# Layered transformer forward pass with memory, sparse, latent and differential attention

A Trainium2 kernel in Tile, and a series of changes to it. Each change is traced through the code, then its result is given.

The kernel runs 512 tokens of width 1024 through several mixer and MLP layers, using operands split into a high and a low `float32r` part so that a product is built from several matmuls. `dense_a` and `dense_b` stream weights through the `raw`, `wh` and `wl` tags and accumulate in PSUM banks of the tags `S`, `T`, `F` and `O`, two banks each. Activations for the matmuls lie transposed in `r16` tiles, of which there are six, and softmax rows lie in five `w4` tiles. `pipeline` interleaves the stages of the attention units by lags and adds `extras` and `fills` at given steps. Tile orders every read and write from the code order and gives a tile its slot at its first write.

## The inputs

The reference program's inputs, by name, type and shape:

~~~text
x: float32 [1, 512, 1024]
mem: float32 [1, 256, 1024]
mix_norm: float32 [2, 1024]
a_w_in: float32 [1, 1024, 2560]
a_conv_w: float32 [1, 3, 768]
b_w_in: float32 [1, 1024, 1060]
b_q_gain: float32 [1, 64]
kv_norm: float32 [1024]
w_kv_shared: float32 [1024, 768]
k_gain: float32 [3, 64]
cmp_pos: float32 [2, 32, 64]
cmp_w1: float32 [2, 2048, 256]
cmp_w2: float32 [2, 256, 64]
rel_bias: float32 [32, 12]
mem_norm: float32 [1024]
mem_w_kv: float32 [2, 1024, 512]
mem_q_gain: float32 [2, 64]
mem_k_gain: float32 [2, 64]
w_out: float32 [2, 1024, 1024]
mlp_norm: float32 [2, 1024]
w_up: float32 [2, 1024, 4096]
w_down: float32 [2, 4096, 1024]
positions_2: int32 [1, 512]
ln_mix_g_2: float32 [2, 1024]
ln_mix_b_2: float32 [2, 1024]
mla_w_dq_2: float32 [1, 1024, 384]
mla_q_norm_2: float32 [1, 384]
mla_w_uq_2: float32 [1, 384, 1536]
mla_w_dkv_2: float32 [1, 1024, 320]
mla_kv_norm_2: float32 [1, 256]
mla_w_ukv_2: float32 [1, 256, 2048]
mla_w_o_2: float32 [1, 1024, 1024]
diff_w_qkv_2: float32 [1, 1024, 3072]
diff_lambda_q1_2: float32 [1, 64]
diff_lambda_k1_2: float32 [1, 64]
diff_lambda_q2_2: float32 [1, 64]
diff_lambda_k2_2: float32 [1, 64]
diff_subln_2: float32 [1, 128]
diff_w_o_2: float32 [1, 1024, 1024]
ln_ffn_g_2: float32 [2, 1024]
ln_ffn_b_2: float32 [2, 1024]
ffn_w_up_2: float32 [2, 1024, 4096]
ffn_w_down_2: float32 [2, 4096, 1024]
~~~

## The kernel

This version passes the check below. Parts that the changes do not touch are left out, as marked.

~~~python
import math
from contextlib import ExitStack
import numpy as np
import concourse.bass as bass
import concourse.tile as tile
from concourse import mybir
from concourse._compat import with_exitstack
FT = mybir.dt.float32
FR = mybir.dt.float32r
I32 = mybir.dt.int32
AF = mybir.ActivationFunctionType
OP = mybir.AluOpType
AX = mybir.AxisListType
PSUM = bass.MemoryType.PSUM
DRAM = bass.MemoryType.DRAM
P = 128
S = 512
D = 1024
NEG = -1e30
ALPHA = 4.0 ** 0.25
LAMBDA_INIT = 0.8 - 0.6 * math.exp(-0.3)
TWO_PI = 2.0 * math.pi
MAGIC = 12582912.0
NH = 12
MT = 4
@with_exitstack
def model_kernel(ctx: ExitStack, tc: tile.TileContext, I, out, tap=lambda *a: None, stop=0):
    nc = tc.nc
    cst = ctx.enter_context(tc.tile_pool(name="cst", bufs=1))
    strm = ctx.enter_context(tc.tile_pool(name="strm", bufs=3))
    prs = ctx.enter_context(tc.tile_pool(name="prs", bufs=6))
    big = ctx.enter_context(tc.tile_pool(name="big", bufs=6))
    wrk = ctx.enter_context(tc.tile_pool(name="wrk", bufs=5))
    sml = ctx.enter_context(tc.tile_pool(name="sml", bufs=22))
    psp = ctx.enter_context(tc.tile_pool(name="psp", bufs=3, space=PSUM))
    drm = ctx.enter_context(tc.tile_pool(name="drm", bufs=1, space=DRAM))
    def dram(src, off, dims):
        return bass.AP(tensor=src.tensor, offset=src.offset + off, ap=dims)
    def w4(name="w4"):
        return wrk.tile([P, 1024], FT, name=name, tag="w4")
    def small(w, name="st"):
        t = sml.tile([P, 12], FT, name=name, tag="st")
        return t[:, :w]
    def pair(name="pr"):
        h = prs.tile([P, 1024], FR, name=name + "h", tag="wh")
        l = prs.tile([P, 1024], FR, name=name + "l", tag="wl")
        return h, l
    rot = {"S": 0, "T": 0, "on": True}
    def bank(tag, name):
        return psp.tile([P, 512], FT, name=name, tag=tag, bufs=2)
    def turn(kind, name):
        n = rot[kind]
        rot[kind] = n + 1
        return bank("F" if rot["on"] and n % 3 == 2 else kind, name)
    def bankS(name="ps"):
        return turn("S", name)
    def bankT(name="pt"):
        return turn("T", name)
    def bankF(name="pf"):
        return bank("F", name)
    def bankB(name="po"):
        return bank("O", name)
    def bankST(name="pp"):
        return bankS(name + "s"), bankT(name + "t")
    def order(later, earlier):
        tc.add_manual_dep(
            later.ins, earlier.ins.name,
            mybir.DependencyInfo(mybir.DependencyClass.NoSync, mybir.DependencyReason.DATA),
            reason="bank order")
    def mm(o, a, b, start, stop):
        return nc.tensor.matmul(o, a, b, start=start, stop=stop, skip_group_check=True)
# ... lines 72 to 78 left out
    ident = cst.tile([P, P], FT, name="ident")
# ... lines 80 to 82 left out
    mhalf = cst.tile([P, 16], FT, name="mhalf")
# ... lines 84 to 86 left out
    x = cst.tile([P, MT, D], FT, name="x")
    def r16(name, dtype=FR):
        return big.tile([P, 4096], dtype, name=name, tag="r16")
    def new_xT(name="xT"):
        return tuple(r16(name + c).rearrange("p (k n) -> p k n", k=8) for c in "hl")
    def bcast_row(src, off, n, name="gb"):
        t = wrk.tile([P, 1024], FT, name=name, tag="gb", bufs=2)
# ... lines 94 to 102 left out
    def wraw(segs):
        raw = strm.tile([P, 1024], FT, name="raw", tag="raw")
# ... lines 105 to 111 left out
    def wload(segs, ncols, gain=None):
# ... lines 113 to 119 left out
        return h, l
    def wcols(src, ld, k, c0, n, base=0):
        return wload([(0, (n,), dram(src, base + k * P * ld + c0, [[ld, P], [1, n]]))], n)
    def wblk(src, ld, k0, nk, c0, n, base=0):
        h, l = wload([(0, (nk, n), dram(src, base + k0 * P * ld + c0, [[ld, P], [P * ld, nk], [1, n]]))], nk * n)
        return (h[:, :nk * n].rearrange("p (k n) -> p k n", k=nk),
                l[:, :nk * n].rearrange("p (k n) -> p k n", k=nk))
    def wblk_segs(src, ld, k0, nk, c0, n, base=0):
        return [(0, (nk, n), dram(src, base + k0 * P * ld + c0, [[ld, P], [P * ld, nk], [1, n]]))]
    def dense_a(nK, lhs, weights, chunks, evac, tail=4, ntok=MT, late=None, ahead=3, hook=None):
        nch = len(chunks)
        dst = {}
        def alloc(t):
            if t in dst:
                return
            if nch == 2:
                if t == 0:
                    rot["S"] = rot["T"] = 0
                dst[t] = list(bankST("acc")) if t < 3 else [bankB("acc"), bankB("acc")]
            else:
                dst[t] = [bankT("acc") if t % 2 else bankS("acc")]
        W = {}
        def step(k, t, cs=range(nch)):
            alloc(t)
            wh, wl = W[k]
            lh, ll = lhs(k, t)
            for a, b, st, sp in ((lh, wh, k == 0, False), (lh, wl, False, False), (ll, wh, False, k == nK - 1)):
                for c in cs:
                    c0, c1 = chunks[c]
                    mm(dst[t][c][:, :c1 - c0], a, b[:, c0:c1], st, sp)
        head = max(0, nK - tail)
        k0 = 0
        if late is not None:
            k0 = min(ahead, nK)
            for k in range(k0):
                W[k] = weights(k)
            for t in range(ntok):
                if t == 2:
                    late()
                for k in range(k0):
                    step(k, t)
        for k in range(k0, head):
            W[k] = weights(k)
            for t in range(ntok):
                step(k, t)
        k0 = max(k0, head)
        for k in range(k0, nK):
            W[k] = weights(k)
        if hook:
            hook()
        for t in range(ntok):
            if nch == 2 and t == ntok - 1:
                for c in range(2):
                    for k in range(k0, nK):
                        step(k, t, (c,))
            else:
                for k in range(k0, nK):
                    step(k, t)
            evac(t, [dst[t][c][:, :c1 - c0] for c, (c0, c1) in enumerate(chunks)])
    def dense_b(xh, xl, nK, nU, weights, late, early, pre=None):
        def part_first(ps, its, a, b):
            firsts = []
            for p in range(3):
                for k in range(nK):
                    w, xx = its[k // 4][p // 2], (xh, xl, xh)[p]
                    for m in range(2):
                        i = mm(ps[m][:, a:b], w[:, k % 4, m * P:(m + 1) * P], xx[:, k, a:b],
                               p == 0 and k == 0, p == 2 and k == nK - 1)
                        if p == 0 and k == 0:
                            firsts.append(i)
            return firsts
        def part(ps, its, a, b, after):
            firsts = []
            for m in range(2):
                for k in range(nK):
                    wh, wl = its[k // 4]
                    ch = wh[:, k % 4, m * P:(m + 1) * P]
                    cl = wl[:, k % 4, m * P:(m + 1) * P]
                    i = mm(ps[m][:, a:b], ch, xh[:, k, a:b], k == 0 and a == 0, False)
                    if k == 0:
                        if after:
                            order(i, after[m])
                        firsts.append(i)
                    mm(ps[m][:, a:b], ch, xl[:, k, a:b], False, False)
                    mm(ps[m][:, a:b], cl, xh[:, k, a:b], False, k == nK - 1)
            return firsts
        W = dict(pre or {})
        def load(u):
            if u < nU and u not in W:
                W[u] = [weights(u, k0) for k0 in range(0, nK, 4)]
        st = []
        for u in range(2):
            load(u)
            ps = bankST("pu")
            if pre and u in pre:
                st.append((ps, part_first(ps, W[u], 0, 256)))
            else:
                st.append((ps, part(ps, W[u], 0, 256, None)))
        late()
        for u, (ps, f) in enumerate(st):
            part(ps, W[u], 256, 512, f)
            if u == 1 and early:
                load(2)
            yield ps
        for u in range(2, nU):
            load(u)
            ps = bankST("pu")
            part(ps, W[u], 0, 512, None)
            if early:
                load(u + 1)
            yield ps
    def to_xT(xT, t, src, late=False):
        ts_ = slice(t * P, (t + 1) * P)
        for a, ps in enumerate((bankB("xt"), bankB("xt")) if late else bankST("xt")):
            for k in range(4):
                c0 = (4 * a + k) * P
                nc.tensor.transpose(ps[:, k * P:(k + 1) * P], src[:, c0:c0 + P], ident)
            ks_ = slice(4 * a, 4 * a + 4)
            split(xT[0][:, ks_, ts_], xT[1][:, ks_, ts_], ps.rearrange("p (k n) -> p k n", k=4))
    def rms_rstd(src, n=D, eps=1e-6):
        sq = w4("sq")
        ss = small(1, "ss")
        nc.scalar.activation(sq[:, :n], src, AF.Square, accum_out=ss)
        return rstd_of(ss, 1, n, eps)
    def rms_norm(src, gb):
# ... lines 245 to 265 left out
    def layer_norm(t, ps, gb, bb, alpha=ALPHA, dst=None):
# ... lines 267 to 278 left out
        for c in (slice(0, 512), slice(512, D)) if dst is not None else (slice(0, D),):
            nc.vector.scalar_tensor_tensor(xt[:, c], xg[:, c], r, bb[:, c], op0=OP.mult, op1=OP.add)
            if dst is not None:
                nc.sync.dma_start(dst[:, c], xt[:, c])
    def head_norm(dst, src, nh, eps=1e-6, np_=P):
        sq = w4("hsq")[:np_]
        nc.scalar.activation(sq[:, :nh * 64], src, AF.Square)
        ss = small(nh, "hss")[:np_]
        nc.vector.reduce_sum(ss, sq[:, :nh * 64].rearrange("p (h d) -> p h d", d=64), axis=AX.X)
        r = rstd_of(ss, nh, 64, eps)
        nc.vector.tensor_tensor(dst.rearrange("p (h d) -> p h d", d=64),
                                src.rearrange("p (h d) -> p h d", d=64),
                                r[:, :, None].to_broadcast([np_, nh, 64]), op=OP.mult)
# ... lines 292 to 302 left out
    G = cst.tile([P, P], FT, name="G")
    def params():
        rows = cst.tile([P, P], FT, name="rows", tag="rows")
# ... lines 306 to 324 left out
    def gcol(key, i=0, p0=0, p1=P):
        return G[p0:p1, r0[key] + i:r0[key] + i + 1]
    def stack(dst0, dst1, T, key):
        for dst, p0 in ((dst0, 0), (dst1, 64)):
            g_in = gcol(key, 0, p0, p0 + 64) if key else None
            g_lo = gcol(key, 0, 0, 64) if key else None
            src = T[p0:p0 + 64]
            if key:
                nc.scalar.activation(dst[0:64], src, AF.Copy, scale=g_in)
                nc.vector.scalar_tensor_tensor(dst[64:128], src, g_lo, dst[0:64].bitcast(FT),
                                               op0=OP.mult, op1=OP.subtract)
            else:
                nc.scalar.activation(dst[0:64], src, AF.Copy)
                nc.vector.tensor_sub(dst[64:128], src, dst[0:64].bitcast(FT))
    def pipeline(units, lags, extras=None, fills=None, started=0):
        extras, fills = extras or {}, fills or {}
        end = len(units) + max(lags)
        assert max(list(extras) + list(fills) + [0]) < end
        for s in range(min(list(extras) + [0]), end):
            for e in extras.get(s, ()):
                e()
            for i, lag in enumerate(lags):
                if (started if i == 0 else 0) <= s - lag < len(units):
                    units[s - lag][i]()
            for e in fills.get(s, ()):
                e()
    def soft_half(half, scores, bias, scale):
        sp = [bankS("sp"), bankS("sp")]
        z = w4("z").rearrange("p (b n) -> p b n", b=2)
        mx, sm, rc = small(2, "mx"), small(2, "sm"), small(2, "rc")
        for b in range(2):
            i = 2 * half + b
            scores(sp[b][:, :max(256, (i + 1) * P)], i)
        for b in range(2):
            i = 2 * half + b
            nq = (i + 1) * P
            nc.vector.tensor_tensor_reduce(out=z[:, b, :nq], in0=sp[b][:, :nq], in1=bias(i),
                                           scale=-scale, scalar=3e38, op0=OP.add, op1=OP.min,
                                           accum_out=mx[:, b:b + 1])
            nc.scalar.activation(z[:, b, :nq], z[:, b, :nq], AF.Exp, scale=-1.0, bias=mx[:, b:b + 1],
                                 accum_out=sm[:, b:b + 1])
        nc.vector.reciprocal(rc, sm)
        return z, rc
# ... lines 368 to 372 left out
    def mask_of(i):
        return cmask[:, 384 - i * P:512]
    def scale_half(half, z, rc, sc=(1.0, 1.0)):
        for b in range(2):
            nq = (2 * half + b + 1) * P
            nc.gpsimd.tensor_scalar(z[:, b, :nq], z[:, b, :nq], rc[:, b:b + 1], sc[b], op0=OP.mult, op1=OP.mult)
    def probs_T(half, z):
# ... lines 380 to 383 left out
        for a in range(half + 1):
            T = bankT("pT")
# ... lines 386 to 397 left out
        return tile_of
    def av(o, vs, pt, nkt, first=True, last=True):
        for kt in range(nkt):
            vh, vl = vs(kt)
# ... lines 402 to 404 left out
            mm(o, vl, ph, False, last and kt == nkt - 1)
    def av_stack(o, vs, pt, nkt, first=True, last=True):
        for kt in range(nkt):
            ph, pl = pt(kt)
            mm(o, vs(kt), ph, first and kt == 0, False)
            mm(o, vs(kt), pl, False, last and kt == nkt - 1)
    def unstack(h, l, o, tmp):
        nc.scalar.activation(tmp, o[64:128], AF.Copy)
        nc.vector.tensor_add(tmp, o[0:64], tmp)
        nc.scalar.activation(h, tmp, AF.Copy)
        nc.gpsimd.tensor_tensor(l, tmp, h.bitcast(FT), op=OP.subtract)
# ... lines 416 to 421 left out
    def mem_kv(L, mT):
        ks, v = pair("mkv")
        ks = ks.rearrange("p (h n) -> p h n", h=4)
        v = v.rearrange("p (t h s d) -> p t h s d", t=2, h=4, s=2)
        its = {}
        def weights(k):
            if k % 2 == 0:
                its[k // 2] = wblk(I["mem_w_kv"], 512, k, 2, 0, 512, base=L * D * 512)
            h, l = its[k // 2]
            return h[:, k % 2, :], l[:, k % 2, :]
        kn = w4("kn").rearrange("p (t n) -> p t n", t=2)
        def evac(t, ps):
            head_norm(kn[:, t, :256], ps[0][:, :256], 4)
            split(v[:, t, :, 0, :], v[:, t, :, 1, :], ps[0][:, 256:].rearrange("p (h d) -> p h d", h=4))
        dense_a(8, lambda k, t: (mT[0][:, k, t * P:(t + 1) * P], mT[1][:, k, t * P:(t + 1) * P]),
                weights, [(0, 512)], evac, ntok=2)
        def finish():
            T = bankB("mkT").rearrange("p (a n) -> p a n", a=2)
            for t in range(2):
                for a in range(2):
                    nc.tensor.transpose(T[:, a, t * P:(t + 1) * P], kn[:, t, a * P:(a + 1) * P], ident)
            kv = ks.rearrange("p (a b) n -> p a b n", b=2)
            stack(kv[:, :, 0, :], kv[:, :, 1, :], T, f"mkg{L}")
            return ks, v
        return finish
    def mem_attention(L, qm, ks, v, oT):
        qs = []
        for a in range(2):
            T = bankB("mqT"), bankB("mqT")
            dup_T(T, dup_heads(qm[:, :, a * P:(a + 1) * P]))
            h, l = pair("mq")
            h, l = (v.rearrange("p (b n) -> p b n", b=2) for v in (h, l))
            for b in range(2):
                split(h[:, b, :], l[:, b, :], T[b], gcol(f"mqg{L}"))
            qs.append((h, l))
        units = []
        for i in range(0, MT, 2):
            for a in range(2):
                st = {}
                def first(i=i, a=a, st=st):
                    qh, ql = qs[a]
                    mx, sm, rc = small(4, "mmx"), small(4, "msm"), small(4, "mrc")
                    z = w4("mz").rearrange("p (a n) -> p a n", a=4)
                    for b in range(2):
                        sp = bankS("ms").rearrange("p (i n) -> p i n", i=2)
                        prev = None
                        for d in range(2):
                            qc = slice((i + d) * P, (i + d + 1) * P)
                            m1 = mm(sp[:, d, :], qh[:, b, qc], ks[:, 2 * a + b, :], d == 0, False)
                            if prev is not None:
                                order(m1, prev)
                            prev = mm(sp[:, d, :], ql[:, b, qc], ks[:, 2 * a + b, :], False, d == 1)
                        nc.vector.tensor_reduce(mx[:, 2 * b:2 * b + 2], sp, axis=AX.X, op=OP.max, negate=True)
                        for d in range(2):
                            c = 2 * b + d
                            nc.scalar.activation(z[:, c, :], sp[:, d, :], AF.Exp, bias=mx[:, c:c + 1],
                                                 accum_out=sm[:, c:c + 1])
                    nc.vector.reciprocal(rc, sm)
                    for d in range(4):
                        nc.gpsimd.tensor_scalar(z[:, d, :], z[:, d, :], rc[:, d:d + 1], 1.0, op0=OP.mult, op1=OP.mult)
                    st["z"] = z
                def second(i=i, a=a, st=st):
                    c0 = i * P
                    h, l = pair("mpt")
                    for b in range(2):
                        T = bankT("mT")
                        for kt in range(2):
                            for d in range(2):
                                o = kt * 256 + d * P
                                nc.tensor.transpose(T[:, o:o + P], st["z"][:, 2 * b + d, kt * P:(kt + 1) * P], ident)
                        split(h[:, b * 512:(b + 1) * 512], l[:, b * 512:(b + 1) * 512], T)
                    h, l = (v.rearrange("p (b k n) -> p b k n", b=2, k=2) for v in (h, l))
                    for b in range(2):
                        ob = bankB("mo")[:, :256]
                        av_stack(ob, lambda kt: v[:, kt, 2 * a + b].rearrange("p s d -> p (s d)"), lambda kt: (h[:, b, kt], l[:, b, kt]), 2)
                        p0 = slice(b * 64, b * 64 + 64)
                        unstack(oT[0][p0, 6 + a, c0:c0 + 256], oT[1][p0, 6 + a, c0:c0 + 256], ob, st["z"][p0, b, :])
                units.append((first, second))
        return units
    def xT_lhs(xT):
        return lambda k, t: (xT[0][:, k, t * P:(t + 1) * P], xT[1][:, k, t * P:(t + 1) * P])
    def wrounds(src, ld, c0, n, key=None):
        its = {}
        nk = 1024 // n
        def weights(k):
            b = k // nk
            if b not in its:
                m = min(nk, 8 - b * nk)
                its[b] = wload([(0, (m, n), dram(src, b * nk * P * ld + c0, [[ld, P], [P * ld, m], [1, n]]))], m * n,
                               [gcol(key, b * nk + a) for a in range(m)] if key else None)
            h, l = its[b]
            a = (k % nk) * n
            return h[:, a:a + n], l[:, a:a + n]
        return weights
    def mem_q(xT, weights, hook=None):
        qm = w4("qm").rearrange("p (t n) -> p t n", t=MT)
        dense_a(8, xT_lhs(xT), weights, [(0, 256)], tail=8,
                evac=lambda t, ps: head_norm(qm[:, t, :], ps[0], 4), hook=hook)
        return qm
    C2 = [(0, 512), (512, 1024)]
    def w_out(src, base, oT, after, ks=range(8)):
        lhs = xT_lhs(oT)
        dense_a(len(ks), lambda k, t: lhs(ks[k], t), lambda k: wcols(src, D, ks[k], 0, D, base=base), C2, after)
    def w_out_part(src, base, oT, ks, alpha=None):
        lhs = xT_lhs(oT)
        todo = []
        W = {}
# ... lines 529 to 553 left out
        return todo
    def seven(buf, k0, src, base, first, alpha):
        a11, a12, a21, a22 = (buf[:, 4 * k:4 * k + 4, 256 * t:256 * t + 256] for t, k in ((0, 0), (0, 1), (1, 0), (1, 1)))
        slots = [r16("rw", FT).rearrange("p (s k n) -> p s k n", s=4, k=2) for _ in range(2)]
# ... lines 558 to 561 left out
        def load(b, kh, nh):
            for i in range(2):
                nc.sync.dma_start(b[i], dram(src, base + (k0 + 4 * kh + 2 * i) * P * D + nh * 512,
                                             [[D, P], [P * D, 2], [1, 512]]))
# ... lines 566 to 615 left out
        def loads():
            load(b11, 0, 0)
            load(b12, 0, 1)
        return loads, [product("A", b11, a11, lambda: load(b22, 1, 1), True, 0, 0),
                       product("B", b11, "s", op5, True, 1, 1),
                       product("A", b11, "s", op6, False, 0, 1),
                       product("B", b22, "s", op3, False, 0, 1),
                       product("A", b12, "s3", op7, False, 1, 1),
                       product("B", b21, a12, None, True, 0, 0),
                       product("A", b21, a22, lambda: minus(b21, b21, b11), False, 1, 0)]
    def mlp(L, box, w_up, w_down, after, hook=None, tail=3, alpha=None):
        xT = box["xT"]
        wd = L * 4096 * D
        ups = dense_b(xT[0], xT[1], 8, 16,
                      lambda u, k0: wblk(w_up, 4096, k0, 4, u * 256, 256, base=L * D * 4096), box["late"], True)
        rot["on"] = False
        todo = []
        last = []
        r2 = None
        for u in range(16):
            if u % 4 == 0:
# ... lines 637 to 639 left out
                r2 = r16("r2", FT).rearrange("p (k n) -> p k n", k=8)
            ps = next(ups)
            rr = w4("rr").rearrange("p (a n) -> p a n", a=2)
            for m in range(2):
                nc.scalar.activation(rr[:, m, :], ps[m], AF.Relu)
                nc.vector.scalar_tensor_tensor(r2[:, (2 * u) % 8 + m, :], ps[m], 0.0, rr[:, m, :],
                                               op0=OP.max, op1=OP.mult)
            for _ in range(2 if u % 4 < 3 else 1):
                if todo:
                    operands, products, evacuation = todo.pop(0)
                    operands()
                    for e in last:
# ... lines 652 to 654 left out
        for e in last:
            e()
        rot["on"] = True
        rs = {}
        def lhs(k, t):
            if k not in rs:
                h, l = pair("r")
                h, l = (v.rearrange("p (a n) -> p a n", a=2) for v in (h, l))
                split(h, l, r2[:, k:k + 2, :])
                rs[k], rs[k + 1] = (h[:, 0], l[:, 0]), (h[:, 1], l[:, 1])
            return rs[k][0][:, t * P:(t + 1) * P], rs[k][1][:, t * P:(t + 1) * P]
        dense_a(8, lhs, lambda k: wcols(w_down, D, 24 + k, 0, D, base=wd), C2, after, tail=tail, hook=hook)
    rope_tab = {}
    def rotary():
        rt = w4("rt")
        posi, posf, invf = rt[:, 480:484].bitcast(I32), rt[:, 484:488], rt[:, 488:528]
        nc.sync.dma_start(posi, dram(I["positions_2"], 0, [[1, P], [P, MT]]))
# ... lines 672 to 690 left out
        tabs = cst.tile([P, 576], FT, name="tabs", tag="vk")
# ... lines 692 to 702 left out
    def rope(dst, src, t, nh, nf, key):
# ... lines 704 to 714 left out
        nc.vector.tensor_tensor(dst[:, :, :2 * nf], a, b, op=OP.add)
    def a_segs(u, k0):
        return wblk_segs(I["a_w_in"], 2560, k0, 4, (768, 1536, 0)[u % 3] + u // 3 * 256, 256)
    def halves(t):
# ... lines 719 to 728 left out
    cbias = cst.tile([P, NH * 56], FT, name="cbias", tag="bias").rearrange("p (h m) -> p h m", h=NH)
    gd = drm.tile([NH, 640], FT, name="gd")
# ... lines 731 to 789 left out
    def tables():
        pc = bankB("cb")
        for m in range(31):
            o = 640 + 16 * (30 - m)
            nc.tensor.transpose(pc[:, m * NH:(m + 1) * NH], gs[:, o:o + P], ident[0:NH, 0:NH])
        nc.vector.tensor_copy(cbias[:, :, 0:31].rearrange("p h m -> p m h"),
                              pc[:, :31 * NH].rearrange("p (m h) -> p m h", h=NH))
    pre = {u: [halves(prw[2 * u + a]) for a in range(2)] for u in range(2)}
    oT = new_xT("oT")
    zu = dense_b(xT[0], xT[1], 8, 9,
                 lambda u, k0: wblk(I["a_w_in"], 2560, k0, 4, (768, 1536, 0)[u % 3] + u // 3 * 256, 256),
                 lambda: [to_xT(xT, t, xl[t], True) for t in (2, 3)], True, pre)
    m0 = {}
    def side(n):
        if n == 0:
            m0["m"] = mem_norms()
        if n == 1:
            mT = r16("mT").rearrange("p (s k n) -> p s k n", s=2, k=8)
            m0["T"] = mT[:, 0], mT[:, 1]
            for t in range(2):
                to_xT(m0["T"], t, m0["m"][t])
            m0["q"] = mem_q(xT, wrounds(I["a_w_in"], 2560, 2304, 256))
        if n == 2:
            m0["kv"] = mem_kv(0, m0["T"])
        if n == 3:
            m0["u"] = mem_attention(0, m0["q"], *m0["kv"](), oT)
            m0["u"][0][0]()
        if 4 <= n <= 6:
            m0["u"][n - 3][0]()
            m0["u"][n - 4][1]()
        if n == 6:
            m0["kv1"] = mem_kv(1, m0["T"])
        if n == 7:
            m0["u"][3][1]()
            m0["kv1"] = m0["kv1"]()
            tables()
    for j in range(3):
        pc = next(zu)
        if j == 0:
            params()
        cs = w4("cs").rearrange("p (a n) -> p a n", a=2)
        for m in range(2):
            nc.scalar.activation(cs[:, m, :], pc[m], AF.Copy)
        side(3 * j)
        pu = next(zu)
        for m in range(2):
            nc.vector.tensor_tensor(cs[:, m, :], pu[m], cs[:, m, :], op=OP.mult)
# ... lines 837 to 864 left out
    def load_cw():
        cw.extend(r16("cw" + c).rearrange("p (k n) -> p k n", n=256) for c in "hl")
        for k in range(0, 16, 4):
            raw = strm.tile([P, 1024], FT, name="raw", tag="raw").rearrange("p (k n) -> p k n", k=4)
# ... lines 869 to 879 left out
    vk = cst.tile([P, 576], FR, name="vk", tag="vk")
# ... lines 881 to 895 left out
    def stack_keys(b):
        T = bankB("kT"), bankB("kT")
        dup_T(T, dup_heads(kvt[:, :, 256 + b * P:256 + (b + 1) * P]))
        for g in range(2):
            split(kd[:, b, g, 0, :], kd[:, b, g, 1, :], T[g], gcol(f"kg{b + 1}"))
    def compress(b):
# ... lines 902 to 942 left out
        T = bankB("hT")
# ... lines 944 to 946 left out
        if b == 0:
# ... lines 948 to 954 left out
            T = bankB("kcT")
# ... lines 956 to 978 left out
    extras = {}
    def at(step, fn):
        extras.setdefault(step, []).append(fn)
    nq = [kvn[:, 2176:3712], None]
    for n_, u in enumerate((4, 5, 0, 1, 2, 3)):
        g = u // 3
        pu = {}
        def prep1(u=u, g=g, pu=pu, n_=n_):
# ... lines 987 to 989 left out
            T = bankT("qT")
# ... lines 991 to 995 left out
            strip = wrk.tile([P, 2, S], FT, name="strip", tag="gb", bufs=2)
# ... lines 997 to 1035 left out
        def prep3(u=u, pu=pu):
            z = pu["z"]
            T = bankT("cT")
# ... lines 1039 to 1047 left out
        for j in range(2):
            for half in range(2):
                pts = {}
                for b in range(2):
                    st = {}
                    def first(u=u, g=g, j=j, half=half, b=b, st=st, pu=pu):
                        def scores(o, i):
                            nn = o.shape[-1]
                            for s in range(2):
                                mm(o, pu["q"][:, j, i * P:(i + 1) * P], kd[:, b, g, s, :nn], s == 0, s == 1)
                        z, rc = soft_half(half, scores, lambda i: falling(pu["strip"][:, j, :nkeys(i)]), 1.0)
                        hcol = (2 * u + j) * 3 + 1 + b
                        scale_half(half, z, rc, [gates[:, 2 * half + a, hcol:hcol + 1] for a in range(2)])
                        st["z"] = z
                    def turned(half=half, st=st):
                        st["pt"] = probs_T(half, st["z"])
                    def second(u=u, g=g, j=j, half=half, b=b, st=st, pu=pu, pts=pts):
                        pt = st["pt"]
                        if b == 0:
                            pts["o"] = bankB("no")[:, :256]
                        ob = pts["o"]
                        av_stack(ob, lambda kt: vv[:, kt, b, g].rearrange("p s d -> p (s d)"), pt, 2 * half + 2,
                                 first=b == 0, last=False)
                        if b == 1:
                            c0 = half * 256
                            mm(ob, vcs[:, g, j].rearrange("p s d -> p (s d)"), pu["pc"][:, c0:c0 + 256], False, True)
                            p0 = slice(j * 64, j * 64 + 64)
                            unstack(*(o[p0, u, c0:c0 + 256].rearrange("p (t n) -> p t n", t=2) for o in oT),
                                    ob.rearrange("p (t n) -> p t n", t=2),
                                    qt[p0, 2 * half:2 * half + 2, u * P:(u + 1) * P])
                    units.append((first, turned, second))
    rnd = [wrounds(I["w_kv_shared"], 768, 0, 512, "kvn"), wrounds(I["w_kv_shared"], 768, 512, 256, "kvn"),
           wrounds(I["b_w_in"], 1060, 804, 256, "mixn"), wrounds(I["b_w_in"], 1060, 512, 292, "mixn"),
           *(wrounds(I["b_w_in"], 1060, c * 256, 256, "mixn") for c in range(2))]
    def rnd_pre(n, ks=(0, 2)):
        return lambda: [rnd[n](k) for k in ks]
    dense_a(8, xT_lhs(xT), rnd[0], [(0, 512)], evac_kv(256, 0), late=box2["late"], ahead=4, hook=rnd_pre(1))
    dense_a(8, xT_lhs(xT), rnd[1], [(0, 256)], evac_kv(0, 1), tail=8, hook=rnd_pre(2))
    next(c0_)
    next(c1_)
    qm = mem_q(xT, rnd[2], rnd_pre(3, (0, 3)))
    next(c0_)
    kd = r16("kd").rearrange("p (b g s n) -> p b g s n", b=2, g=2, s=2)
    qtv = r16("qt", FT)
    qt = qtv[:, :MT * 768].rearrange("p (t n) -> p t n", t=MT)
    gates = qtv[:, 3072:3216].rearrange("p (t n) -> p t n", t=MT)
    stack_keys(0)
    dense_a(8, xT_lhs(xT), rnd[3], [(0, 292)], evac_q2)
    next(c1_)
    for e in extras.pop(-5):
        e()
    next(c0_)
    rnd_pre(4, (0, 4))()
    next(c1_)
    next(c0_)
    next(c1_)
    units[0][0]()
    stack_keys(1)
    dense_a(8, xT_lhs(xT), rnd[4], [(0, 256)], lambda t, ps: head_norm(qt[:, t, 0:256], ps[0], 4))
    for e in extras.pop(-3):
        e()
    rnd_pre(5, (0, 4))()
    dense_a(8, xT_lhs(xT), rnd[5], [(0, 256)], lambda t, ps: head_norm(qt[:, t, 256:512], ps[0], 4))
    oT = new_xT("oT")
    tap("qt", qt)
    tap("gates", gates)
    tap("vcs", vcs.bitcast(FT))
    tap("cbias", cbias)
    mu = []
    at(1, lambda: mu.extend(mem_attention(1, qm, *m0["kv1"], oT)))
    for n in range(4):
        at(2 * n + 3, lambda n=n: mu[n][0]())
        at(3 * n + 5, lambda n=n: mu[n][1]())
    fills = {}
    for n, e in enumerate(w_out_part(I["w_out"], D * D, oT, (4, 5, 6, 7))):
        fills[18 + 4 * n] = [e]
    at(50, lambda: rot.update(on=False))
    pipeline(units, (0, 2, 3), extras, fills, 1)
    rot["on"] = True
    tap("oT1h", oT[0].bitcast(FT))
    tap("oT1l", oT[1].bitcast(FT))
    after, box = next_xT(res_norm(bcast_row(I["mlp_norm"], D, D)))
    w_out(I["w_out"], D * D, oT, after, range(4))
    tap("x2", x)
# ... lines 1132 to 1141 left out
    def ln_rows(kind, L):
        return (bcast_row(I[f"ln_{kind}_g_2"], L * D, D), bcast_row(I[f"ln_{kind}_b_2"], L * D, D))
    def ln_next(rows_, alpha=ALPHA):
        def norm(t, ps):
            layer_norm(t, ps, *rows_, alpha)
            return x[:, t, :]
        return next_xT(norm)
    cmask = cst.tile([P, NH * 56], FT, name="cmask", tag="bias")[:, :512]
# ... lines 1150 to 1199 left out
        def evac(t, ps):
            rope(qr[:, t, :].rearrange("p (h d) -> p h d", d=64), ps[0].rearrange("p (h d) -> p h d", d=64),
                 t, 4, 32, "mla")
# ... lines 1203 to 1205 left out
    for hp in range(4):
# ... lines 1207 to 1217 left out
        def queries(hp=hp, gp=gp):
            T = bankT("qpT")
# ... lines 1220 to 1226 left out
        for hh in range(2):
# ... lines 1228 to 1245 left out
            for half in range(2):
                st = {}
                def first(hp=hp, hh=hh, half=half, st=st, ph=ph, gp=gp):
                    (qkh, qkl), qp = ph["qk"], gp["qp"]
                    def scores(o, i):
                        nn = o.shape[-1]
                        qs_ = slice(i * P, (i + 1) * P)
                        mm(o, qkh[:, qs_], qkh[:, 512:512 + nn], True, False)
                        mm(o, qkh[:, qs_], qkl[:, 512:512 + nn], False, False)
                        mm(o, qkl[:, qs_], qkh[:, 512:512 + nn], False, False)
                        mm(o, qp[:, hh, qs_], kps[:, 0, :nn], False, False)
                        mm(o, qp[:, hh, qs_], kps[:, 1, :nn], False, True)
                    z, rc = soft_half(half, scores, mask_of, 192.0 ** -0.5)
                    scale_half(half, z, rc)
                    st["z"] = z
                def turned(half=half, st=st):
                    st["pt"] = probs_T(half, st["z"])
                def second(h=h, hh=hh, half=half, st=st, gp=gp):
                    pt = st["pt"]
                    ob = bankB("lo")[:, :256]
                    v = gp["v"]
                    hc = slice(hh * P, (hh + 1) * P)
                    av(ob, lambda kt: (v[:, 0, kt, hc], v[:, 1, kt, hc]), pt, 2 * half + 2)
                    c0 = half * 256
                    split(oT[0][:, h, c0:c0 + 256], oT[1][:, h, c0:c0 + 256], ob)
# ... lines 1271 to 1295 left out
    nlam = cst.tile([P, 1], FT, name="nlam")
    nc.vector.tensor_tensor(nlam, lp[:, 1:2], lp[:, 0:1], op=OP.subtract)
    nc.vector.tensor_scalar(nlam, nlam, -LAMBDA_INIT, None, op0=OP.add)
    ones = cst.tile([P, P], FT, name="ones", tag="rows")
# ... lines 1300 to 1305 left out
    def diff_round(r, bank):
        c = slice(r % 2 * 2048, r % 2 * 2048 + 2048)
        qk = dqk[:, c].rearrange("p (a t n) -> p a t n", a=2, t=MT)
        v = dvv[:, c].rearrange("p (s t n) -> p s t n", s=2, t=MT)
        todo = []
        for part in range(3):
            for t in range(MT):
                def unit(part=part, t=t):
                    n = 3 * r + part
                    if t == 0:
                        diff_w(n, 0)
                        diff_w(n, 1)
                    if t == 2:
                        diff_w(n + 1, 0)
                    if t == 9:
                        diff_w(n + 1, 1)
                    ps = bank(t)[:, :256]
                    ts_ = slice(t * P, (t + 1) * P)
                    for k in range(8):
                        wh, wl = (w[:, k % 4, :] for w in dw[n, k // 4])
                        mm(ps, xT[0][:, k, ts_], wh, k == 0, False)
                        mm(ps, xT[0][:, k, ts_], wl, False, False)
                        mm(ps, xT[1][:, k, ts_], wh, False, k == 7)
                    if part == 2:
                        split(v[:, 0, t, :], v[:, 1, t, :], ps)
                        return
                    nc.scalar.activation(qk[:, part, t, :], ps, AF.Copy)
                    if t == MT - 1:
                        rope_all(qk[:, part].rearrange("p t (h d) -> p t h d", d=64))
                todo.append(unit)
        return qk, v, todo
    def rope_all(v):
        cc, ss = rope_tab["diff"]
        w = w4("rope")[:, :512].rearrange("p (a t h f) -> p a t h f", a=2, t=MT, h=4)
        nc.vector.tensor_tensor(w[:, 0], v[:, :, :, :16], cc[:, :, None, :].to_broadcast([P, MT, 4, 16]), op=OP.mult)
        for c in range(2):
            nc.vector.tensor_tensor(w[:, 1, :, :, c * 8:(c + 1) * 8], v[:, :, :, (1 - c) * 8:(2 - c) * 8],
                                    ss[:, :, None, c * 8:(c + 1) * 8].to_broadcast([P, MT, 4, 8]), op=OP.mult)
        nc.vector.tensor_tensor(v[:, :, :, :16], w[:, 0], w[:, 1], op=OP.add)
    rot["on"] = False
    rounds = [diff_round(0, lambda t: (bankS, bankT, bankS, bankT)[t]("df"))]
    for n, e in enumerate(rounds[0][2]):
        if n == 3:
            box2["late"]()
        e()
    oT = new_xT("oT")
    units = []
    extras = {}
    fills = {}
    for r in range(1, 4):
        def fill(r=r, n=0):
            if n == 0:
                rounds.append(diff_round(r, lambda t: bankF("df")))
            for e in rounds[r][2][3 * n:3 * n + 3]:
                e()
        for n in range(4):
# ... lines 1362 to 1365 left out
    for h in range(8):
        ph = {}
        def head(h=h, ph=ph):
            qk, ph["v"], _ = rounds[h // 2]
            hc = slice(h % 2 * P, (h % 2 + 1) * P)
            T = bankST("dqT")
# ... lines 1372 to 1375 left out
            T = bankB("dkT")
            for t in range(MT):
                nc.tensor.transpose(T[:, t * P:(t + 1) * P], qk[:, 1, t, hc], ident)
            k2 = wrk.tile([P, 2, S], FR, name="dk", tag="gb", bufs=2)
            stack(k2[:, 0, :], k2[:, 1, :], T, None)
            ph["q"], ph["k"] = (qh, ql), k2
        for half in range(2):
            st = {}
            def first(h=h, half=half, st=st, ph=ph):
                (qh, ql), k2 = ph["q"], ph["k"]
                zs = []
                for s in range(2):
                    def scores(o, i):
                        nn = o.shape[-1]
                        mm(o, qh[:, s, i * P:(i + 1) * P], k2[:, s, :nn], True, False)
                        mm(o, ql[:, s, i * P:(i + 1) * P], k2[:, s, :nn], False, True)
                    zs.append(soft_half(half, scores, mask_of, 0.125))
                (z1, r1), (z2, r2) = zs
                scale_half(half, z2, r2, (nlam, nlam))
                for b in range(2):
                    nq = (2 * half + b + 1) * P
                    nc.vector.scalar_tensor_tensor(z1[:, b, :nq], z1[:, b, :nq], r1[:, b:b + 1], z2[:, b, :nq],
                                                   op0=OP.mult, op1=OP.add)
                st["z"] = z1
            def turned(half=half, st=st):
                st["pt"] = probs_T(half, st["z"])
            def second(h=h, half=half, st=st, ph=ph):
                pt = st["pt"]
                ob = bankB("do")
                v = ph["v"]
                hc = slice(h % 2 * P, (h % 2 + 1) * P)
                av(ob[:, :256], lambda kt: (v[:, 0, kt, hc], v[:, 1, kt, hc]), pt, 2 * half + 2)
                while pend:
                    pend.pop()()
                w = w4("dn").rearrange("p (a n) -> p a n", a=4)
                nc.scalar.activation(w[:, 0, :], ob[:, :256], AF.Square)
                for b in range(2):
                    mm(ob[:, 256 + b:257 + b], w[:, 0, b * P:(b + 1) * P], ones[:, 0:1], True, True)
                r = rstd_of(ob[:, 256:258], 2, P, 1e-6)
                def third():
                    for b in range(2):
                        nc.tensor.transpose(ob[:, 256 + b * P:256 + (b + 1) * P], r[:, b:b + 1].to_broadcast([P, P]), ident)
                    nc.scalar.activation(w[:, 2, :], ob[:, 256:], AF.Copy)
                    nc.vector.tensor_tensor(w[:, 3, :], ob[:, :256], w[:, 2, :], op=OP.mult)
                    c0 = half * 256
                    split(oT[0][:, h, c0:c0 + 256], oT[1][:, h, c0:c0 + 256], w[:, 3, :], gcol("sub"))
                pend.append(third)
            units.append((first, turned, second))
        at(2 * h - 1, head)
    pipeline(units, (0, 1, 2), extras, fills)
    pend.pop()()
    rot["on"] = True
    tap("oT3h", oT[0].bitcast(FT))
    after, box = ln_next(ln_rows("mix", 1), 1.0)
    w_out(I["diff_w_o_2"], 0, oT, after, range(4, 8))
    tap("x6", x)
    rows_ = ln_rows("ffn", 1)
    def after(t, ps):
        layer_norm(t, ps, *rows_, alpha=1.0, dst=out[0, t * P:(t + 1) * P, :])
    mlp(1, box, I["ffn_w_up_2"], I["ffn_w_down_2"], after, tail=4, alpha=ALPHA)
def bucket_onehots():
    def bucket(d):
# ... lines 1438 to 1451 left out
_INS = ['x', 'mem', 'mix_norm', 'a_w_in', 'a_conv_w', 'b_w_in', 'b_q_gain', 'kv_norm', 'w_kv_shared', 'k_gain',
# ... lines 1453 to 1457 left out
def kernel(**inputs):
# ... lines 1459 to 1465 left out
    for name, a in data.items():
        arrays[f"in_{name}_dram"] = a
        I[name] = nc.dram_tensor(f"in_{name}_dram", a.shape, mybir.dt.from_np(a.dtype), kind="ExternalInput").ap()
    out = nc.dram_tensor("out_0_dram", (1, S, D), FT, kind="ExternalOutput").ap()
# ... lines 1470 to 1474 left out
~~~

## The check

Each version is built for the chip and then run in the instruction-level simulator with its race detector on. The run must end, and the outputs must be finite and agree with the reference within bounds. A version can fail by a data race (a PSUM bank conflict among them), a semaphore race, a deadlock, NaN or inf, wrong values, a read of memory that it has not written, or a refusal by the build. The simulator fills memory that was never written with NaN and refuses most reads of bytes that still belong to an earlier tile. Tile gives a tile its slot at its first write; tiles of one tag take their slots in the order in which the code first writes them, while other ready work may be reordered; a deadlock over slots is found when the kernel is built.

## Change 1, to the kernel above

~~~diff
--- before.py
+++ after.py
@@ -658,8 +658,13 @@
         rs = {}
         def lhs(k, t):
             if k not in rs:
-                h, l = pair("r")
-                h, l = (v.rearrange("p (a n) -> p a n", a=2) for v in (h, l))
+                if hook:
+                    h, l = pair("r")
+                    h, l = (v.rearrange("p (a n) -> p a n", a=2) for v in (h, l))
+                else:
+                    if k == 0:
+                        rs["t"] = new_xT("r")
+                    h, l = (v[:, k:k + 2, :] for v in rs["t"])
                 split(h, l, r2[:, k:k + 2, :])
                 rs[k], rs[k + 1] = (h[:, 0], l[:, 0]), (h[:, 1], l[:, 1])
             return rs[k][0][:, t * P:(t + 1) * P], rs[k][1][:, t * P:(t + 1) * P]
~~~

In `mlp`, the last `dense_a` takes its `lhs` operand pairs from one `new_xT("r")` allocation of two `r16` tiles when no `hook` is given, and from `pair("r")` otherwise. Two things are to be checked: whether tag `r16` has slots for both `r` tiles while `r2` is live, and whether each slice `v[:, k:k + 2, :]` is written by `split` before `step` reads it.

`new_xT("r")` makes two tiles of tag `r16`, which has `bufs=6` in pool `big`. The request comes at the first `lhs(0, t)`, after all sixteen `next(ups)` and after the closing `for e in last:`. The readers of `box["xT"]` and of the `rw` slots of `seven` therefore stand earlier in the code, and none of them needs an `r` tile, so their slots come free without it. At that point only the last `r2` must live beside the new pair: three slots of six. An `after` that goes on to write a next `xT` pair does so only after the last read of `r2`, which makes it four.

`step` evaluates `lhs(k, t)` before its `mm` calls. `dense_a` visits `k` upward from 0, so `k == 0` creates `rs["t"]` before any other `k` asks for it, and the key `"t"` never equals an integer. Each even `k` that is missing runs `split` on `v[:, k:k + 2, :]`, shape [P, 2, 512] like `r2[:, k:k + 2, :]`, and sets `rs[k]` and `rs[k + 1]`.

The four calls, at 0, 2, 4 and 6, fill all eight blocks, and each matmul reads a block whose `split` is already traced. Tile orders that read after the write.

Verdict: it passes the check.

Result: the version passed the check.

## Change 2, to the kernel above

~~~diff
--- before.py
+++ after.py
@@ -458,28 +458,28 @@
         for i in range(0, MT, 2):
             for a in range(2):
                 st = {}
-                def first(i=i, a=a, st=st):
+                def first(b, i=i, a=a, st=st):
                     qh, ql = qs[a]
-                    mx, sm, rc = small(4, "mmx"), small(4, "msm"), small(4, "mrc")
-                    z = w4("mz").rearrange("p (a n) -> p a n", a=4)
-                    for b in range(2):
-                        sp = bankS("ms").rearrange("p (i n) -> p i n", i=2)
-                        prev = None
-                        for d in range(2):
-                            qc = slice((i + d) * P, (i + d + 1) * P)
-                            m1 = mm(sp[:, d, :], qh[:, b, qc], ks[:, 2 * a + b, :], d == 0, False)
-                            if prev is not None:
-                                order(m1, prev)
-                            prev = mm(sp[:, d, :], ql[:, b, qc], ks[:, 2 * a + b, :], False, d == 1)
-                        nc.vector.tensor_reduce(mx[:, 2 * b:2 * b + 2], sp, axis=AX.X, op=OP.max, negate=True)
-                        for d in range(2):
-                            c = 2 * b + d
-                            nc.scalar.activation(z[:, c, :], sp[:, d, :], AF.Exp, bias=mx[:, c:c + 1],
-                                                 accum_out=sm[:, c:c + 1])
+                    if b == 0:
+                        st["z"] = w4("mz").rearrange("p (a n) -> p a n", a=4)
+                    z = st["z"]
+                    mx, sm, rc = small(2, "mmx"), small(2, "msm"), small(2, "mrc")
+                    sp = bankS("ms").rearrange("p (i n) -> p i n", i=2)
+                    prev = None
+                    for d in range(2):
+                        qc = slice((i + d) * P, (i + d + 1) * P)
+                        m1 = mm(sp[:, d, :], qh[:, b, qc], ks[:, 2 * a + b, :], d == 0, False)
+                        if prev is not None:
+                            order(m1, prev)
+                        prev = mm(sp[:, d, :], ql[:, b, qc], ks[:, 2 * a + b, :], False, d == 1)
+                    nc.vector.tensor_reduce(mx, sp, axis=AX.X, op=OP.max, negate=True)
+                    for d in range(2):
+                        nc.scalar.activation(z[:, 2 * b + d, :], sp[:, d, :], AF.Exp, bias=mx[:, d:d + 1],
+                                             accum_out=sm[:, d:d + 1])
                     nc.vector.reciprocal(rc, sm)
-                    for d in range(4):
-                        nc.gpsimd.tensor_scalar(z[:, d, :], z[:, d, :], rc[:, d:d + 1], 1.0, op0=OP.mult, op1=OP.mult)
-                    st["z"] = z
+                    for d in range(2):
+                        nc.gpsimd.tensor_scalar(z[:, 2 * b + d, :], z[:, 2 * b + d, :], rc[:, d:d + 1], 1.0,
+                                                op0=OP.mult, op1=OP.mult)
                 def second(i=i, a=a, st=st):
                     c0 = i * P
                     h, l = pair("mpt")
@@ -496,7 +496,7 @@
                         av_stack(ob, lambda kt: v[:, kt, 2 * a + b].rearrange("p s d -> p (s d)"), lambda kt: (h[:, b, kt], l[:, b, kt]), 2)
                         p0 = slice(b * 64, b * 64 + 64)
                         unstack(oT[0][p0, 6 + a, c0:c0 + 256], oT[1][p0, 6 + a, c0:c0 + 256], ob, st["z"][p0, b, :])
-                units.append((first, second))
+                units.append((lambda first=first: first(0), lambda first=first: first(1), second))
         return units
     def xT_lhs(xT):
         return lambda k, t: (xT[0][:, k, t * P:(t + 1) * P], xT[1][:, k, t * P:(t + 1) * P])
@@ -814,13 +814,15 @@
         if n == 3:
             m0["u"] = mem_attention(0, m0["q"], *m0["kv"](), oT)
             m0["u"][0][0]()
+            m0["u"][0][1]()
         if 4 <= n <= 6:
             m0["u"][n - 3][0]()
-            m0["u"][n - 4][1]()
+            m0["u"][n - 3][1]()
+            m0["u"][n - 4][2]()
         if n == 6:
             m0["kv1"] = mem_kv(1, m0["T"])
         if n == 7:
-            m0["u"][3][1]()
+            m0["u"][3][2]()
             m0["kv1"] = m0["kv1"]()
             tables()
     for j in range(3):
~~~

The change splits the score stage of `mem_attention` into one call per `b`, makes each unit a tuple of three, and updates the calls in `side`. Two things are to be checked: whether the `z` tile shared by both `first` calls keeps its `w4` slot until `second` has read it, and whether every caller, including the `mu` extras, runs `second` for each unit.

`first(0)` takes `w4("mz")` into `st["z"]`, `first(1)` fills the other two blocks, and a slot is released only after a tile's last accessor. In `side` the tile lasts from one `n` to the next, so `mz` tiles take two of the five `w4` slots, as they did before. The extras keep the steps `2 * n + 3` and `3 * n + 5`, so no `mz` lives longer there than it did. The slot holds.

In `side`, element 2 runs for units 0, 1 and 2 at `n` 4, 5 and 6, and for unit 3 at `n == 7`. The extras still call only `mu[n][0]` and `mu[n][1]`, which are now `first(0)` and `first(1)`. `second` never runs for layer 1.

`second` is what writes `oT[0][p0, 6 + a, ...]`; the pipeline units write blocks `u` 0 to 5. `w_out_part(I["w_out"], D * D, oT, (4, 5, 6, 7))` reads blocks 6 and 7. Before this `oT`, the first `xT` and `oT` pairs, `mT`, `kd` and `qt` already make seven tiles for six `r16` slots. The unwritten blocks are bytes of an earlier tile, and their read is refused.

Verdict: it reads memory that it has not written, or goes out of bounds.

Result: the version read memory that it had not written, or went out of bounds.

~~~text
RuntimeError: Attempt to read data for sbuf tensor oTh_5763 (id: 764) accessed memory that's potentially conflicting with
  - xTh_4308 (line 89, id: 562)
~~~

## Change 3, to the kernel above

This one passes the check and is taken as given; later changes start from it.

~~~diff
--- before.py
+++ after.py
@@ -458,28 +458,28 @@
         for i in range(0, MT, 2):
             for a in range(2):
                 st = {}
-                def first(i=i, a=a, st=st):
+                def first(b, i=i, a=a, st=st):
                     qh, ql = qs[a]
-                    mx, sm, rc = small(4, "mmx"), small(4, "msm"), small(4, "mrc")
-                    z = w4("mz").rearrange("p (a n) -> p a n", a=4)
-                    for b in range(2):
-                        sp = bankS("ms").rearrange("p (i n) -> p i n", i=2)
-                        prev = None
-                        for d in range(2):
-                            qc = slice((i + d) * P, (i + d + 1) * P)
-                            m1 = mm(sp[:, d, :], qh[:, b, qc], ks[:, 2 * a + b, :], d == 0, False)
-                            if prev is not None:
-                                order(m1, prev)
-                            prev = mm(sp[:, d, :], ql[:, b, qc], ks[:, 2 * a + b, :], False, d == 1)
-                        nc.vector.tensor_reduce(mx[:, 2 * b:2 * b + 2], sp, axis=AX.X, op=OP.max, negate=True)
-                        for d in range(2):
-                            c = 2 * b + d
-                            nc.scalar.activation(z[:, c, :], sp[:, d, :], AF.Exp, bias=mx[:, c:c + 1],
-                                                 accum_out=sm[:, c:c + 1])
+                    if b == 0:
+                        st["z"] = w4("mz").rearrange("p (a n) -> p a n", a=4)
+                    z = st["z"]
+                    mx, sm, rc = small(2, "mmx"), small(2, "msm"), small(2, "mrc")
+                    sp = bankS("ms").rearrange("p (i n) -> p i n", i=2)
+                    prev = None
+                    for d in range(2):
+                        qc = slice((i + d) * P, (i + d + 1) * P)
+                        m1 = mm(sp[:, d, :], qh[:, b, qc], ks[:, 2 * a + b, :], d == 0, False)
+                        if prev is not None:
+                            order(m1, prev)
+                        prev = mm(sp[:, d, :], ql[:, b, qc], ks[:, 2 * a + b, :], False, d == 1)
+                    nc.vector.tensor_reduce(mx, sp, axis=AX.X, op=OP.max, negate=True)
+                    for d in range(2):
+                        nc.scalar.activation(z[:, 2 * b + d, :], sp[:, d, :], AF.Exp, bias=mx[:, d:d + 1],
+                                             accum_out=sm[:, d:d + 1])
                     nc.vector.reciprocal(rc, sm)
-                    for d in range(4):
-                        nc.gpsimd.tensor_scalar(z[:, d, :], z[:, d, :], rc[:, d:d + 1], 1.0, op0=OP.mult, op1=OP.mult)
-                    st["z"] = z
+                    for d in range(2):
+                        nc.gpsimd.tensor_scalar(z[:, 2 * b + d, :], z[:, 2 * b + d, :], rc[:, d:d + 1], 1.0,
+                                                op0=OP.mult, op1=OP.mult)
                 def second(i=i, a=a, st=st):
                     c0 = i * P
                     h, l = pair("mpt")
@@ -496,7 +496,7 @@
                         av_stack(ob, lambda kt: v[:, kt, 2 * a + b].rearrange("p s d -> p (s d)"), lambda kt: (h[:, b, kt], l[:, b, kt]), 2)
                         p0 = slice(b * 64, b * 64 + 64)
                         unstack(oT[0][p0, 6 + a, c0:c0 + 256], oT[1][p0, 6 + a, c0:c0 + 256], ob, st["z"][p0, b, :])
-                units.append((first, second))
+                units.append((lambda first=first: first(0), lambda first=first: first(1), second))
         return units
     def xT_lhs(xT):
         return lambda k, t: (xT[0][:, k, t * P:(t + 1) * P], xT[1][:, k, t * P:(t + 1) * P])
@@ -814,13 +814,15 @@
         if n == 3:
             m0["u"] = mem_attention(0, m0["q"], *m0["kv"](), oT)
             m0["u"][0][0]()
+            m0["u"][0][1]()
         if 4 <= n <= 6:
             m0["u"][n - 3][0]()
-            m0["u"][n - 4][1]()
+            m0["u"][n - 3][1]()
+            m0["u"][n - 4][2]()
         if n == 6:
             m0["kv1"] = mem_kv(1, m0["T"])
         if n == 7:
-            m0["u"][3][1]()
+            m0["u"][3][2]()
             m0["kv1"] = m0["kv1"]()
             tables()
     for j in range(3):
@@ -1116,11 +1118,12 @@
     mu = []
     at(1, lambda: mu.extend(mem_attention(1, qm, *m0["kv1"], oT)))
     for n in range(4):
-        at(2 * n + 3, lambda n=n: mu[n][0]())
-        at(3 * n + 5, lambda n=n: mu[n][1]())
+        for b in range(2):
+            at(4 * n + 2 * b + 3, lambda n=n, b=b: mu[n][b]())
+        at(4 * n + 7, lambda n=n: mu[n][2]())
     fills = {}
     for n, e in enumerate(w_out_part(I["w_out"], D * D, oT, (4, 5, 6, 7))):
-        fills[18 + 4 * n] = [e]
+        fills[21 + 3 * n] = [e]
     at(50, lambda: rot.update(on=False))
     pipeline(units, (0, 2, 3), extras, fills, 1)
     rot["on"] = True
~~~

## Change 4, on top of change 3

~~~diff
--- before.py
+++ after.py
@@ -822,7 +822,7 @@
         if n == 6:
             m0["kv1"] = mem_kv(1, m0["T"])
         if n == 7:
-            m0["u"][3][2]()
+            m0["u"][3][1]()
             m0["kv1"] = m0["kv1"]()
             tables()
     for j in range(3):
~~~

In `side`, the call made at `n == 7` on the fourth unit of `m0["u"]` takes element 1 of its tuple instead of element 2. Two things are to be checked: whether all columns of `oT` blocks 6 and 7 are written before they are read, and whether the calls on `m0["u"][3]` leave its `z` complete for its last reader.

`mem_attention` appends its units in the order `i` 0 and 2, `a` 0 and 1 within each, so `m0["u"][3]` has `i=2`, `a=1`. Its element 2, `second`, writes `oT` at block `6 + a`, which is 7, columns `c0:c0 + 256` with `c0 = 2 * P`, that is 256:512, on both partition halves. `side` runs element 2 through `m0["u"][n - 4][2]()` at `n` 4, 5 and 6, which reaches units 0, 1 and 2. At `n == 7` unit 3 now gets element 1. Nothing else writes block 7 in those columns, so they stay unwritten in the first `oT`.

For `z`, unit 3 ran `first(0)` and `first(1)` at `n == 6`. The call at `n == 7` repeats `first(1)`: it rewrites `z[:, 2:4, :]` from the same `qs` and `ks` with new small tiles and normalises them again. `z` is complete, but its reader `second` never comes, and its slot is released after the repeat.

The layer's output projection, whose call is among the lines left out, takes `oT` as matmul operand through `xT_lhs`. For block 7 and tokens 256 to 511 it reads bytes that no instruction has written.

Verdict: it reads memory that it has not written, or goes out of bounds.

Result: the version read memory that it had not written, or went out of bounds.

~~~text
RuntimeError: Attempt to read data for sbuf tensor oTh_200 (id: 47) accessed memory that's uninitialized
~~~
